# A change to a kernel

A Trainium2 kernel in raw Bass. Each change is traced through the code before it is run; then its result is given, and at the end why.

## The inputs

From the reference program:

~~~python
D_MODEL = 1024
BATCH = 1
SEQ = 512
DEPTH = 2
DEC_BATCH = 8
DEC_SEQ = 1
PAST_LEN = 4096
PAGE_SIZE = 128
D_MIX = D_MODEL
POOL_WIDTH = D_MIX // 4
POOL_WINDOWS = (2, 4, 8, 16)
POOL_GROUPS = len(POOL_WINDOWS)
POOL_GROUP_DIM = POOL_WIDTH // POOL_GROUPS
POOL_STATE = max(POOL_WINDOWS) - 1
MLSTM_WIDTH = D_MIX // 2
MLSTM_HEADS = 4
MLSTM_HEAD_DIM = MLSTM_WIDTH // MLSTM_HEADS
MLSTM_CHUNK = 128
GMLP_WIDTH = D_MIX // 4
GMLP_GROUPS = 4
GMLP_GROUP_DIM = GMLP_WIDTH // GMLP_GROUPS
GMLP_CHUNK = 128
D_IN = POOL_WIDTH + 4 * MLSTM_WIDTH + 2 * MLSTM_HEADS + 2 * GMLP_WIDTH
D_FF = 2816
N_EXPERTS = 8
TOP_K = 2
D_FF_EXPERT = 1408
PLE_DIM = 256
N_DENSE = (DEPTH + 1) // 2
N_MOE = DEPTH // 2
RMS_EPS = 1e-6
kernel_name = "hybrid_pool_mlstm_gmlp_decoder_step"
~~~

The reference program's inputs, by name, type and shape:

~~~text
x_prompt: float32 [1, 512, 1024]
x_sample: float32 [8, 1, 1024]
state_pool: float32 [2, 8, 15, 256]
state_mlstm_C: float32 [2, 8, 4, 128, 128]
state_mlstm_n: float32 [2, 8, 4, 128]
state_mlstm_m: float32 [2, 8, 4]
p_prompt: float32 [2, 1, 512, 256]
p_sample: float32 [2, 8, 1, 256]
norm_mix_pre: float32 [2, 1024]
norm_mix_post: float32 [2, 1024]
norm_ffn_pre: float32 [2, 1024]
norm_ffn_post: float32 [2, 1024]
norm_ple: float32 [2, 1024]
w_in: float32 [2, 1024, 2824]
pool_w: float32 [2, 4, 64, 64]
pool_scale: float32 [2, 256]
mlstm_b_i: float32 [2, 4]
mlstm_b_f: float32 [2, 4]
mlstm_norm_w: float32 [2, 512]
gmlp_norm_w: float32 [2, 256]
gmlp_ws: float32 [2, 4, 128, 128]
gmlp_bs: float32 [2, 4, 128]
w_out: float32 [2, 1024, 1024]
ffn_w_gate: float32 [1, 1024, 2816]
ffn_w_up: float32 [1, 1024, 2816]
ffn_w_down: float32 [1, 2816, 1024]
moe_router_w: float32 [1, 1024, 8]
moe_router_b: float32 [1, 8]
moe_w_gate: float32 [1, 8, 1024, 1408]
moe_w_up: float32 [1, 8, 1024, 1408]
moe_w_down: float32 [1, 8, 1408, 1024]
ple_w_gate: float32 [2, 1024, 1024]
ple_w_proj: float32 [2, 256, 1024]
~~~

## The kernel

This version passes the check below. Parts that the changes do not touch are left out, as marked.

~~~python
import concourse.bass as bass
from concourse import mybir
from contextlib import ExitStack
f32 = mybir.dt.float32
f32r = mybir.dt.float32r
u32 = mybir.dt.uint32
ACT = mybir.ActivationFunctionType
ALU = mybir.AluOpType
AXX = mybir.AxisListType.X
P = 128
DEPTH, DM, SEQ, NB = 2, 1024, 512, 8
TOK = SEQ + NB
HALF = TOK // 2
DC = DM // P
TT = SEQ // P
H, DH = 4, 128
NE, FS = 8, 1408
FCH = FS // P
KMAX = FCH
# ... lines 20 to 23 left out
PST = 15
D_IN = 2824
GATE_COL = 2304
GW = 36
Z_POOL, Z_Q, Z_K, Z_V, Z_GV, Z_GU, Z_O = 0, 2, 3, 4, 14, 16, 18
E_AT = (0, 512, 896, 1152)
WIN_P, WOUT_P, GU_P, DOWN_P, PLE_P = 11, 4, 11, 4, 8
LN_EXP_SET = 6
Y_ORDER, Y_PARTS = (0, 1, 6, 7, 2, 3, 4, 5), 8
P_AFTER = (4, 6)
CAP = 160
CAP2 = CAP - P
NSLOT = NE * CAP
SLICES = (2, 0)
RING = 10
E_SLABS = 2 * FCH + DC
def win_base(L):
    return 0 if L == 0 else ple_base(0) + PLE_P
def wout_base(L):
    return win_base(L) + WIN_P
def ffn_base(L):
    return wout_base(L) + WOUT_P
def ple_base(L):
    return ffn_base(L) + SLICES[L] * (GU_P + DOWN_P)
LAST_PAIR = ple_base(DEPTH - 1) + PLE_P - 1
MIX_PRE, MIX_POST, FFN_PRE, FFN_POST, PLE_PRE = range(5)
R_F, R_IG, R_M, R_EM, R_G, R_A = range(6)
C_ID, C_BLK, C_TRI, C_ONE, C_MEAN, C_MEANH, C_INVW, C_RC, C_VAL, C_SEL = 0, 128, 256, 384, 385, 386, 387, 389, 421, 426
NCONST = C_SEL + H * H
def build(nc, A, O):
    ctx = ExitStack()
    with ctx:
        def sb(name, shape, dt=f32):
            return ctx.enter_context(nc.sbuf_tensor(name, shape, dt))
        def sem(name):
            return ctx.enter_context(nc.semaphore(name))
        x = sb("x", [P, DC, TOK])
        zreg = sb("zreg", [P, 23 * TOK])
        xg = zreg[:, 8 * TOK:8 * TOK + 2 * DC * CAP].rearrange("p (a k t) -> p a k t", a=2, t=CAP)
        z = zreg[:, :].rearrange("p (c t) -> p c t", t=TOK)
# ... lines 64 to 76 stand in the diff
                nc.sbuf_tensor("h_lo", [P, DC, TOK], f32r) as h_lo:
            pass
        with nc.sbuf_tensor("y_hi", [P, DC, TOK], f32r) as y_hi, \
                nc.sbuf_tensor("y_lo", [P, DC, TOK], f32r) as y_lo:
            pass
        ra = sb("region_a", [P, 2 * DC * TOK])
        with nc.sbuf_tensor("gs", [P, FCH, CAP], f32) as gs:
            pass
        with nc.sbuf_tensor("gu", [P, FCH, TOK], f32) as gu, nc.sbuf_tensor("ring_more", [P, RING - 8, KMAX * P], f32) as ring_more:
            pass
        with nc.sbuf_tensor("htok", [P, 5, DM], f32) as htok:
            pass
        with nc.sbuf_tensor("rows", [H, 6, TOK], f32) as rows:
            pass
        with nc.sbuf_tensor("yrow", [P, 2, 2, DM], f32) as yrow, nc.sbuf_tensor("ctok", [P, 2, DM], f32) as ctok:
            pass
        with nc.sbuf_tensor("gu_hi", [P, FCH, TOK], f32r) as gu_hi, \
                nc.sbuf_tensor("gu_lo", [P, FCH, TOK], f32r) as gu_lo:
# ... lines 95 to 98 left out
        with nc.sbuf_tensor("p_hi", [P, 2, TOK], f32r) as p_hi, \
                nc.sbuf_tensor("p_lo", [P, 2, TOK], f32r) as p_lo:
            pass
        rc = sb("region_c", [P, 2, 2, EXT])
        with nc.sbuf_tensor("wlo", [P, 4, KMAX * P], f32r) as wlo, nc.sbuf_tensor("whi", [P, 4, KMAX * P], f32r) as whi:
# ... lines 104 to 106 left out
        ytb = sb("ytb", [P, 2, CAP])
        const = sb("const", [P, NCONST])
        cols = sb("cols", [P, 96])
        with nc.sbuf_tensor("ys1", [P, DM], f32) as ys1:
            pass
        gwf = sb("gwf", [P, DC * GW + 92])
        gwh = sb("gwh", [P, DC * GW + 92], f32r)
        gwl = sb("gwl", [P, DC * GW + 92], f32r)
        bdw = sb("bdw", [P, 2, P])
        gate_b = sb("gate_b", [H, 2, DEPTH])
# ... lines 117 to 173 left out
        gr, a = view(ry, heads_at, 2, TOK)
        vnt, a = view(ry, heads_at, 2, TT, P)
# ... lines 176 to 182 stand in the diff
            if n >= 8:
                return ring_more[:, n - 8]
            par, s = (first + n // 4) % 2, n // 2 % 2
            return wreg[:, 4 * (n % 2) + 2 * par + s]
# ... lines 187 to 189 left out
        one = const[:, C_ONE:C_ONE + 1]
        def bcol(c):
            return const[:, c:c + 1].to_broadcast([P, P])
        def pick(k, n, m=P):
            return const[0:k, n:n + 1].to_broadcast([k, m])
        def two(ap):
            return ap.rearrange("p (a b) -> p a b", b=HALF)
# ... lines 197 to 199 left out
        lin = ctx.enter_context(nc.psum_tensor("lin", [P, 4, 512], f32))
        aux = ctx.enter_context(nc.psum_tensor("aux", [P, 4, 512], f32))
        staged = [sem(f"staged{n}") for n in range(4)]
        hi_done, lo_done = sem("hi_done"), sem("lo_done")
        pe_slab = sem("pe_slab")
        pair_free = [sem("pair_free0"), sem("pair_free1")]
        x_in = [sem(f"x_in{n}") for n in range(4)]
        c_in, w_small = sem("c_in"), sem("w_small")
        setup_pool = sem("setup_pool")
        sq_ready, sq_used = sem("sq_ready"), sem("sq_used")
        r_ready = sem("r_ready")
# ... lines 211 to 217 stand in the diff
        m_out = sem("m_out")
        pool_win, pool_v, pool_y, pool_mm = sem("pool_win"), sem("pool_v"), sem("pool_y"), sem("pool_mm")
        g_sq, g_mean, g_r, g_vn, g_t, g_ev, g_mix, g_y = (
            sem(s) for s in ("g_sq", "g_mean", "g_r", "g_vn", "g_t", "g_ev", "g_mix", "g_y"))
        acol_t, acol_ok = sem("acol_t"), sem("acol_ok")
        st_k, st_den, st_d, st_num, st_mean, st_in, st_r, st_y = (
            sem(s) for s in ("st_k", "st_den", "st_d", "st_num", "st_mean", "st_in", "st_r", "st_y"))
        C_in = [sem("C_in0"), sem("C_in1")]
# ... lines 226 to 240 left out
        moe_done, act_out, dve_out = sem("moe_done"), sem("act_out"), sem("dve_out")
        xg_act, xg_dve, ys_act, ys_dve = sem("xg_act"), sem("xg_dve"), sem("ys_act"), sem("ys_dve")
        all_free, all_silu, all_gu = [sem("all_free0"), sem("all_free1")], sem("all_silu"), sem("all_gu")
        yx_t, y_stored, cb_a, cb_b, cb_t, cb_acc = (
            sem(s) for s in ("yx_t", "y_stored", "cb_a", "cb_b", "cb_t", "cb_acc"))
        y_back = [sem("y_back0"), sem("y_back1")]
        rw_lo, rt_lg, rt_max, rt_e, rt_gate, rt_t, rt_row, gb_mm, gb_ok = (
            sem(s) for s in ("rw_lo", "rt_lg", "rt_max", "rt_e", "rt_gate", "rt_t", "rt_row", "gb_mm", "gb_ok"))
# ... lines 249 to 257 stand in the diff
            else:
                first = 0
            if turns - first > 1:
                with eng.Fori(2 * first, 2 * turns, 2) as i:
                    for a in range(2):
                        body(i + (base + a), i + a, (par + a) % 2)
                done = 2 * turns
            else:
                done = 2 * first
            for i in range(done, pairs):
                body(base + i, i, (par + i) % 2)
        def y_from(k):
            return Z_POOL + k if k < 2 else Z_O + k - 2 if k < 6 else Z_GU + k - 6
        def z_in(eng, L, n):
            eng.wait_ge(pair_free[n % 2], win_base(L) + n // 2 + 1)
# ... lines 273 to 275 left out
        def kcs(phase):
            return {"win": (8, 8), "wout": (8, 8), "gu": (8, 8), "down": (11, 11), "ple": (8, 2)}[phase]
        @block.sync
        def _(sp):
# ... lines 280 to 288 left out
            def loads(base, pairs, par, srcs, kc):
                def body(q, i, par):
# ... lines 291 to 332 left out
        def _(pool):
# ... lines 334 to 346 left out
            pool.memset(epsc[:, :], EPS)
            pool.memset(bdw[:, :, :], 0.0)
# ... lines 349 to 355 stand in the diff
                    pool.wait_ge(ut_ready, N * DC + c + 1)
                    pool.tensor_tensor(x[:, c], x[:, c], ut[:, 1], ALU.add).then_inc(x_pool, 1)
            for L in range(DEPTH):
                if L:
                    pool.wait_ge(h_ready, DC * 3 * L)
# ... lines 361 to 428 left out
                for h in range(H):
                    hn = H * L + h
                    for i in range(TT):
# ... lines 432 to 434 left out
                        masked = pool.affine_select(out=at, in_=at, compare_op=ALU.is_ge, fill=0.0,
                                                    base=0, pattern=[[1, P]], channel_multiplier=-1)
# ... lines 437 to 464 left out
                pool.dma_start(O["new_gmlp_v_sample"][L], z[:, Z_GV:Z_GV + 2, SEQ:TOK]).then_inc(out_st, 16)
                for h in range(H - 1):
                    pool.wait_ge(sig_o, H * L + h + 1)
                    pool.wait_ge(hy, H * L + h + 1)
                    at = z[:, Z_O + h, 0:SEQ]
# ... lines 470 to 475 stand in the diff
                    for n in range(2):
                        half = yslot[NSLOT:NSLOT + 1, n * (DM // 2):(n + 1) * (DM // 2)]
# ... lines 478 to 481 left out
                pool.wait_ge(r_ready, 5 * L + 3)
# ... lines 483 to 521 left out
            pool.wait_ge(C_st, 16 * H * DEPTH)
        @block.tensor
        def _(pe):
            def mm(out, lhsT, rhs, start=True, stop=True):
                return nc.tensor.matmul(out, lhsT, rhs, start=start, stop=stop)
            pe.wait_ge(c_in, 32)
            def mean(N, c):
                pe.wait_ge(sq_ready, N * DC + c + 1)
# ... lines 530 to 538 stand in the diff
                pe.wait_ge(lo_done, q * 2 + (s + 1))
                if not (isinstance(q, int) and q == 0):
                    pe.wait_ge(pair_free[s], q)
                for k in ks:
                    whk, wlk = whi[:, w, k * P:(k + 1) * P], wlo[:, w, k * P:(k + 1) * P]
                    st, en = k == ks[0], k == ks[-1]
                    if ready is not None:
                        ready(k)
                    for a in range(2):
                        o = lin[:, 2 * s + a, 0:HALF]
                        mm(o, whk, two(rhs_hi[:, k])[:, a], st, False)
                        mm(o, whk, two(rhs_lo[:, k])[:, a], False, False)
# ... lines 551 to 563 stand in the diff
                    last = mm(out[:, b:b + 1], Cb[:, h % 2, b], z[:, Z_Q + 3 * h, SEQ + b:SEQ + b + 1])
                last.then_inc(cq_done, 1)
            def mixers(L, n):
# ... lines 567 to 650 left out
                if n == 20:
# ... lines 652 to 656 left out
                    for j in range(2):
                        pe.wait_ge(g_ev, 2 * L + j + 1)
                        for i in range(TT):
                            for g in range(2):
                                last = mm(aux[64 * g:64 * g + 64, 1 + j, i * P:(i + 1) * P], vnt[:, j, i, 64 * g:64 * g + 64], wmT[:, 2 * j + g, :])
# ... lines 662 to 692 stand in the diff
                            pe.wait_ge(r_ready, 5 * L + 3)
                        for t in range(TT):
                            nc.tensor.transpose(aux[:, 2 + c % 2, t * P:(t + 1) * P], ht[:, c % 2, t * P:(t + 1) * P], ident)
                        nc.tensor.transpose(aux[0:NB, c % 2, 0:P], ht[:, c % 2, SEQ:TOK], ident).then_inc(hx_t, 1)
                if L:
                    pe.wait_ge(h_ready, DC * (3 * L + 2))
# ... lines 699 to 802 left out
                    for t in range(5):
# ... lines 804 to 807 left out
                        for c in range(DC):
                            last = nc.tensor.transpose(lin[:, 2 * (t % 2) + c // 4, (c % 4) * P:(c % 4) * P + n],
                                                       ctok[0:n, t % 2, c * P:(c + 1) * P], ident[0:n, 0:n])
                        last.then_inc(cb_t, 1)
                    pe.wait_ge(cb_acc, 5)
# ... lines 813 to 830 stand in the diff
                return nc.scalar.activation(out, in_, ACT.Copy, **k)
            def split(q, par, s, kc):
# ... lines 833 to 839 stand in the diff
                    nc.scalar.activation(spare[:, :], epsc[:, :], table)
                par = base % 2 if par is None else par
                def pair(q, i, par, nxt):
                    for s in range(2):
# ... lines 844 to 850 stand in the diff
            for s in range(2):
                split(0, 0, s, DC)
            def square(N, c, src):
                if N or c >= 4:
                    act.wait_ge(sq_used, N * DC + max(c - 3, 0))
                nc.scalar.activation(two(sq[:, c % 4]), src, ACT.Square).then_inc(sq_ready, 1)
            def root(N):
                act.wait_ge(sq_used, (N + 1) * DC)
                nc.scalar.activation(two(rn), aux[:, 0:2, 0:HALF], ACT.Ln, bias=epsc[:, :])
                act.drain()
                nc.scalar.activation(rn, rn, ACT.Exp, scale=-0.5).then_inc(r_ready, 1)
# ... lines 862 to 864 left out
            def norm_x(N, ready=None):
                for c in range(DC):
                    if ready is not None:
# ... lines 868 to 880 stand in the diff
                        cp(htok[:, 0:TT, c * P:(c + 1) * P], aux[:, 2 + c % 2, :].rearrange("p (t d) -> p t d", d=P))
                        cp(htok[0:NB, TT, c * P:(c + 1) * P], aux[0:NB, c % 2, 0:P]).then_inc(hx_ok, 1)
            def rsqrt(out, in_, eps=True):
                if eps:
                    nc.scalar.activation(out, in_, ACT.Ln, bias=epsc[:, :])
                else:
                    nc.scalar.activation(out, in_, ACT.Ln)
# ... lines 888 to 893 stand in the diff
                    nc.scalar.activation(rows[:, R_G, SEQ:TOK], rows[:, R_G, SEQ:TOK], ACT.Exp)
                    nc.scalar.activation(rows[:, R_A, SEQ:TOK], rows[:, R_A, SEQ:TOK], ACT.Exp)
# ... lines 896 to 911 left out
                if h is not None:
# ... lines 913 to 922 left out
                    for i in range(TT):
                        nc.scalar.activation(E[:, E_AT[i]:E_AT[i] + SEQ - i * P], aux[:, 3, i * P:SEQ], ACT.Exp,
                                             bias=acol[:, i, h:h + 1]).then_inc(e_ready, 1)
                h = head_of(n, 7)
                if h is not None:
# ... lines 928 to 938 left out
                    if h:
                        act.wait_ge(cq_done, H * L + h)
                        cp(numS[:, h - 1, :], aux[:, 2, 132:140])
                    if h == H - 1:
# ... lines 943 to 948 stand in the diff
                    act.wait_ge(cq_done, H * (L + 1))
                    cp(numS[:, H - 1, :], aux[:, 0, 0:NB])
# ... lines 951 to 969 left out
                if n == 20:
# ... lines 971 to 977 left out
                    nc.scalar.activation(sqS[:, :, :], sqS[:, :, :], ACT.Exp, scale=-0.5).then_inc(st_r, 1)
            for L in range(DEPTH):
# ... lines 980 to 1010 stand in the diff
                        nc.scalar.activation(z[:, n], z[:, n], ACT.Exp, scale=-1.0).then_inc(sig_o, 1)
                act.wait_ge(pool_y, 2 * L + 2)
                for k in Y_ORDER:
# ... lines 1014 to 1020 left out
                def take_wout(s, q, i):
                    n = 2 * i + s
                    act.wait_ge(pe_slab, q * 2 + (s + 1))
                    square(5 * L + 1, n, lin[:, 2 * s:2 * s + 2, 0:HALF])
                    cp(two(acc[:, n]), lin[:, 2 * s:2 * s + 2, 0:HALF]).then_inc(pair_free[s], 1)
                    if n in P_AFTER:
                        j = P_AFTER.index(n)
                        act.wait_ge(p_in, 16 * (L + 1))
# ... lines 1029 to 1041 stand in the diff
                    cp(grow[:, 0:SEQ], aux[0:NE, 3, :])
                    act.drain()
                    cp(grow[:, SEQ:TOK], aux[0:NE, 2, 0:NB]).then_inc(rt_row, 1)
                    def slots_act(e, k):
                        act.wait_ge(xg_t, e * DC + (k + 1))
                        cp(xg[:, e % 2, k], aux[:, k % 2, 0:CAP]).then_inc(xg_act, 1)
# ... lines 1048 to 1096 left out
                    for t in range(5):
# ... lines 1098 to 1101 left out
                        cp(ctok[0:n, t % 2, :], yrow[0:n, t % 2, 0, :], scale=gwt[0:n, t, 0:1]).then_inc(cb_a, 1)
                    act.wait_ge(cb_acc, 5)
                else:
                    for e in range(SLICES[0]):
# ... lines 1106 to 1115 stand in the diff
                            act.wait_ge(pair_free[s], q + 1)
                            square(5 * L + 3, 2 * i + s, two(acc[:, 2 * i + s]))
                        if e == 0:
                            stream(b + GU_P, DOWN_P, kcs("down"), kcs("gu"), lambda s, q, i: None)
                        else:
                            stream(b + GU_P, DOWN_P, kcs("down"), kcs("ple"), square_acc, ACT.Ln)
                if L:
                    log_exp_table()
# ... lines 1124 to 1138 stand in the diff
                return nc.vector.tensor_tensor(out, a, b, op)
            def stt(out, a, s, b, op0, op1):
                return nc.vector.scalar_tensor_tensor(out=out, in0=a, scalar=s, in1=b, op0=op0, op1=op1)
            def split(q, par, s, kc):
                slot = 2 * par + s
# ... lines 1144 to 1150 stand in the diff
                        rest = take(s, q, i)
                        if rest and last:
                            rest()
                        if nxt:
# ... lines 1155 to 1164 stand in the diff
                scaled(0)
                for c in range(DC):
                    if c + 1 < DC:
                        if c:
                            dve.wait_ge(h_ready, N * DC + c)
                            if rows_too:
# ... lines 1171 to 1185 stand in the diff
                n = P if t < TT else NB
                dve.wait_ge(cb_t, t + 1)
                o = acc[:, :, t * P:t * P + n].rearrange("p (a c) t -> p a c t", a=2)
# ... lines 1189 to 1194 stand in the diff
                    nc.vector.tensor_tensor_scan(rows[:, R_M, 0:SEQ], rows[:, R_F, 0:SEQ], rows[:, R_IG, 0:SEQ], 0.0, ALU.add, ALU.max)
                    tt(rows[:, R_M, SEQ:TOK], tsm[:, :], rows[:, R_IG, SEQ:TOK], ALU.max).then_inc(gate_scan, 1)
# ... lines 1197 to 1286 left out
                if n == 21:
# ... lines 1288 to 1292 left out
                    tt(at, z[:, Z_Q + 3 * (H - 1), 0:SEQ], at, ALU.mult).then_inc(hy2, 1)
# ... lines 1294 to 1296 left out
            for n in range(4):
                dve.wait_ge(x_in[n], 16)
# ... lines 1299 to 1324 stand in the diff
                    tt(rwl[:, :, :], rwf[:, :, :], rwh[:, :, :].bitcast(f32), ALU.subtract).then_inc(rw_lo, 1)
                else:
# ... lines 1327 to 1378 left out
                if L:
# ... lines 1380 to 1447 left out
                    for t in range(5):
                        n = P if t < TT else NB
                        dve.wait_ge(cb_a, t + 1)
                        stt(ctok[0:n, t % 2, :], yrow[0:n, t % 2, 1, :], gwt[0:n, t, 1:2], ctok[0:n, t % 2, :], ALU.mult, ALU.add).then_inc(cb_b, 1)
# ... lines 1452 to 1454 left out
                else:
                    for e in range(SLICES[0]):
# ... lines 1457 to 1467 stand in the diff
                                   gu_hi[:, bass.ds(i, 1)].rearrange("p a t -> p (a t)").bitcast(f32), ALU.subtract).then_inc(gu_ok, 1)
                            return rest
                        def take_down0(s, q, i):
# ... lines 1471 to 1493 stand in the diff
        "ffn_w_up", "ffn_w_down", "moe_router_w", "moe_router_b", "moe_w_gate", "moe_w_up", "moe_w_down",
        "ple_w_gate", "ple_w_proj"]
# ... lines 1496 to 1501 left out
def kernel(**inputs):
# ... lines 1503 to 1515 left out
    for g, w in enumerate(WINDOWS):
        rows, j = slice(64 * (g % 2), 64 * (g % 2) + 64), g // 2
# ... lines 1518 to 1521 left out
        lead, (K, N) = w.shape[:-2], w.shape[-2:]
# ... lines 1523 to 1526 left out
    down = np.asarray(inputs["ffn_w_down"])[0]
    at = list(range(0, 256))
    for h in range(H):
        for first in (256, 768, 1280):
# ... lines 1531 to 1575 left out
~~~

## The check

Each version is built for the chip and then run in the instruction-level simulator with its race detector on. The run must end, and the outputs must be finite and agree with the reference within bounds. A version can fail by a data race, a semaphore race, a deadlock, NaN or inf, wrong values, a read of memory that it has not written, or a refusal by the build. The simulator fills memory that was never written with NaN and refuses most reads of bytes that still belong to an earlier tile.

## Change 1, to the kernel above

~~~diff
--- before.py
+++ after.py
@@ -64,13 +64,14 @@
         acc = z[:, 0:8]
         sq = z[:, 8:12]
         ht = z[:, 12:14]
-        rn = z[:, 14]
+        rn = z[:, 22]
         sg = z[:, 15]
         sg2 = zreg[:, 15 * TOK:15 * TOK + 2 * CAP].rearrange("p (a t) -> p a t", a=2)
         gt = z[:, 16]
         ut = z[:, 17:19]
         p_raw = z[:, 19:21]
-        gb = z[:, 22]
+        gb = z[:, 21]
+        sq_sum = z[:, 12]
         xs = zreg[:, 17 * TOK:17 * TOK + 2 * DM].rearrange("p (a c) -> p a c", c=DM)
         ys0 = zreg[:, 8 * TOK + 2 * DC * CAP:8 * TOK + 2 * DC * CAP + DM]
         with nc.sbuf_tensor("h_hi", [P, DC, TOK], f32r) as h_hi, \
@@ -176,7 +177,7 @@
         Cb, a = view(rb, 0, 2, NB, P)
         Ct, a = view(rb, a, NB, P)
         assert a <= 2 * (FCH - DC) * TOK
-        pst = zreg[:, 22 * TOK:22 * TOK + 2 * NB * PST].rearrange("p (j b r) -> p j b r", b=NB, r=PST)
+        pst = ytb[:, :, :].rearrange("p a b -> p (a b)")[:, 0:2 * NB * PST].rearrange("p (j b r) -> p j b r", b=NB, r=PST)
         first = wout_base(1) % 2
         def ring(n):
             n %= RING
@@ -211,7 +212,8 @@
         ht_ready, h_hi_ok, h_ready = sem("ht_ready"), sem("h_hi_ok"), sem("h_ready")
         ut_ready, x_dve, x_pool, ple_x = sem("ut_ready"), sem("x_dve"), sem("x_pool"), sem("ple_x")
         gw_in, gw_ok, gw_lo = sem("gw_in"), sem("gw_ok"), sem("gw_lo")
-        gates = sem("gates")
+        gates, gates_in = sem("gates"), sem("gates_in")
+        sg_ok, gt_ok = sem("sg_ok"), sem("gt_ok")
         gate_l1, gate_lf, gate_scan, gate_g, gate_em = (sem(s) for s in
                                                         ("gate_l1", "gate_lf", "gate_scan", "gate_g", "gate_em"))
         lay_in = sem("lay_in")
@@ -249,9 +251,9 @@
         out_st, y_st = sem("out_st"), sem("y_st")
         ctx.enter_context(nc.allow_non_contiguous_dma(reason="per-head rows and state columns are a few words each"))
         block = ctx.enter_context(nc.Block())
-        def pair_loop(eng, base, pairs, par, body, peel=False):
-            turns = (pairs - 1) // 2
-            if peel or isinstance(base, int) and base == 0:
+        def pair_loop(eng, base, pairs, par, body, peel=False, flat=False):
+            turns = 0 if flat else (pairs - 1) // 2
+            if not flat and (peel or isinstance(base, int) and base == 0):
                 for i in range(2):
                     body(base + i, i, (par + i) % 2)
                 first = 1
@@ -349,7 +351,6 @@
             pool.iota(topi[:, 0, :], pattern=[[1, NE]], base=0, channel_multiplier=0)
             pool.drain()
             pool.tensor_copy(iota8[:, :], topi[:, 0, :]).then_inc(setup_pool, 1)
-            pool.memset(ytb[:, :, :], 0.0)
             pool.memset(lg[:, :, :], 0.0)
             def add_x(N):
                 for c in range(1, DC, 2):
@@ -470,6 +471,8 @@
                     pool.tensor_tensor(at, z[:, Z_Q + 3 * h, 0:SEQ], at, ALU.mult).then_inc(hy2, 1)
                 if L == 0:
                     xflat = xslot.rearrange("(p r) c -> p r c", r=NSLOT // P)
+                    pool.memset(ytb[:, :, :], 0.0)
+                    pool.drain()
                     zeros = ytb[:, :, 0:P].rearrange("p a (b c) -> p a b c", b=1)[:, 0].to_broadcast([P, DM // P, P])
                     for n in range(NSLOT // P):
                         pool.dma_start(xflat[:, n].rearrange("p (a c) -> p a c", c=P), zeros).then_inc(x_zero, 16)
@@ -530,9 +533,23 @@
                 for a in range(2):
                     last = mm(aux[:, a, 0:HALF], bcol(C_MEAN), two(sq[:, c % 4])[:, a], c == 0, c == DC - 1)
                 last.then_inc(sq_used, 1)
+            def mean_of_sum(N):
+                pe.wait_ge(sq_used, N * DC + DC - 1)
+                for a in range(2):
+                    mm(aux[:, a, 0:HALF], bcol(C_MEAN), two(sq_sum)[:, a], True, False)
+                pe.wait_ge(sq_ready, N * DC + DC)
+                for a in range(2):
+                    last = mm(aux[:, a, 0:HALF], bcol(C_MEAN), two(sq[:, (DC - 1) % 4])[:, a], False, True)
+                last.then_inc(sq_used, 1)
             def norm(N):
                 for c in range(DC):
                     mean(N, c)
+            def new_h(N, means=None):
+                def ready(k):
+                    pe.wait_ge(h_ready, DC * N + k + 1)
+                    if means is not None and k:
+                        mean(means, k - 1)
+                return ready
             def slab(q, par, s, kc, rhs_hi, rhs_lo, order=None, ready=None):
                 ks = range(kc) if order is None else order
                 w = 2 * par + s
@@ -551,13 +568,16 @@
                     for a in range(2):
                         last = mm(lin[:, 2 * s + a, 0:HALF], wlk, two(rhs_hi[:, k])[:, a], False, en)
                 last.then_inc(pe_slab, 1)
-            def stream(base, pairs, kc, rhs, ready=None, after_slab=None, order=None):
+            def stream(base, pairs, kc, rhs, ready=None, after_slab=None, order=None, after_first=None, flat=False):
                 def body(q, i, par):
                     for s in range(2):
-                        slab(q, par, s, kc[s], *rhs[s], order, ready if isinstance(i, int) and i == 0 and s == 0 else None)
+                        first = isinstance(i, int) and i == 0 and s == 0
+                        slab(q, par, s, kc[s], *rhs[s], order, ready if first else None)
+                        if first and after_first is not None:
+                            after_first()
                         if after_slab is not None:
                             after_slab(2 * i + s)
-                pair_loop(pe, base, pairs, base % 2, body, peel=ready is not None)
+                pair_loop(pe, base, pairs, base % 2, body, peel=ready is not None, flat=flat)
             def read_state(L, h, out):
                 pe.wait_ge(cn_ready, H * L + h + 1)
                 for b in range(NB):
@@ -662,31 +682,33 @@
                         last.then_inc(g_mix, 1)
             hh, yy, gg, pp = (h_hi, h_lo), (y_hi, y_lo), (gu_hi, gu_lo), (p_hi, p_lo)
             for L in range(DEPTH):
-                norm(5 * L)
-                pe.wait_ge(gw_lo, L + 1)
-                for k in range(DC):
-                    pe.wait_ge(h_ready, DC * 3 * L + k + 1)
-                    gk = slice(k * GW, k * GW + P)
-                    for a in range(2):
-                        o = aux[:, 2 + a, 0:HALF]
-                        mm(o, gwh[:, gk], two(h_hi[:, k])[:, a], k == 0, False)
-                        mm(o, gwh[:, gk], two(h_lo[:, k])[:, a], False, False)
-                        last = mm(o, gwl[:, gk], two(h_hi[:, k])[:, a], False, k == DC - 1)
-                last.then_inc(gates, 1)
+                def gates_of():
+                    pe.wait_ge(gw_lo, L + 1)
+                    for k in range(DC):
+                        gk = slice(k * GW, k * GW + P)
+                        for a in range(2):
+                            o = aux[:, 2 + a, 0:HALF]
+                            mm(o, gwh[:, gk], two(h_hi[:, k])[:, a], k == 0, False)
+                            mm(o, gwh[:, gk], two(h_lo[:, k])[:, a], False, False)
+                            last = mm(o, gwl[:, gk], two(h_hi[:, k])[:, a], False, k == DC - 1)
+                    last.then_inc(gates, 1)
                 for n in range(2 * WIN_P):
                     q = win_base(L) + n // 2
-                    slab(q, q % 2, n % 2, DC, h_hi, h_lo)
+                    slab(q, q % 2, n % 2, DC, h_hi, h_lo, None, new_h(3 * L, None if L else 0) if n == 0 else None)
+                    if n == 0:
+                        if L:
+                            mean_of_sum(5 * L)
+                        else:
+                            mean(0, DC - 1)
+                        gates_of()
                     mixers(L, n)
-                def with_wout(n):
-                    if n:
-                        mean(5 * L + 1, n - 1)
-                stream(wout_base(L), WOUT_P, kcs("wout"), (yy, yy), after_slab=with_wout, order=Y_ORDER,
+                stream(wout_base(L), WOUT_P, kcs("wout"), (yy, yy), order=Y_ORDER,
                        ready=lambda k: pe.wait_ge(y_ok, Y_PARTS * L + Y_ORDER.index(k) + 1))
-                mean(5 * L + 1, DC - 1)
-                norm(5 * L + 2)
+                mean_of_sum(5 * L + 1)
                 if L:
+                    norm(5 * L + 2)
                     for c in range(DC):
-                        pe.wait_ge(ht_ready, DC * (3 * L + 1) + c + 1)
+                        pe.wait_ge(ht_ready, c + 1)
                         if c >= 2:
                             pe.wait_ge(hx_ok, c - 1)
                         else:
@@ -813,18 +835,17 @@
                 else:
                     for e in range(SLICES[0]):
                         b = ffn_base(0) + e * (GU_P + DOWN_P)
-                        stream(b, GU_P, kcs("gu"), (hh, hh), ready=(lambda k: pe.wait_ge(h_ready, DC + k + 1)) if e == 0 else None)
+                        if e == 0:
+                            stream(b, GU_P, kcs("gu"), (hh, hh), ready=new_h(1, 2), after_first=lambda: mean(2, DC - 1))
+                        else:
+                            stream(b, GU_P, kcs("gu"), (hh, hh))
                         pe.wait_ge(gu_ok, GU_P * (e + 1))
-                        if e == 0:
-                            stream(b + GU_P, DOWN_P, kcs("down"), (gg, gg))
-                        else:
-                            stream(b + GU_P, DOWN_P, kcs("down"), (gg, gg),
-                                   after_slab=lambda n: mean(5 * L + 3, n - 1) if n else None)
-                            mean(5 * L + 3, DC - 1)
+                        stream(b + GU_P, DOWN_P, kcs("down"), (gg, gg))
+                    mean_of_sum(3)
                 if L:
                     norm(5 * L + 3)
-                norm(5 * L + 4)
-                stream(ple_base(L), PLE_P, kcs("ple"), (hh, pp), ready=lambda k: pe.wait_ge(h_ready, DC * (3 * L + 2) + k + 1))
+                stream(ple_base(L), PLE_P, kcs("ple"), (hh, pp), ready=new_h(3 * L + 2, 5 * L + 4),
+                       after_first=lambda: mean(5 * L + 4, DC - 1), flat=True)
         @block.scalar
         def _(act):
             def cp(out, in_, **k):
@@ -833,7 +854,7 @@
                 slot = 2 * par + s
                 act.wait_ge(staged[slot], (q + (2 - par)) * 8)
                 cp(whi[:, slot, 0:kc * P], wst[:, slot, 0:kc * P]).then_inc(hi_done, 1)
-            def stream(base, pairs, kc, after, take, table=None, par=None):
+            def stream(base, pairs, kc, after, take, table=None, par=None, flat=False):
                 if table == ACT.Ln:
                     log_exp_table()
                 elif table is not None:
@@ -844,7 +865,7 @@
                         if nxt:
                             split(q + 1, 1 - par, s, nxt[s])
                         take(s, q, i)
-                pair_loop(act, base, pairs - 1, par, lambda q, i, par: pair(q, i, par, kc))
+                pair_loop(act, base, pairs - 1, par, lambda q, i, par: pair(q, i, par, kc), flat=flat)
                 pair(base + (pairs - 1), pairs - 1, (par + pairs - 1) % 2, after)
             act.wait_ge(setup_pool, 1)
             act.wait_ge(c_in, 32)
@@ -868,13 +889,19 @@
                         ready(c)
                     square(N, c, two(x[:, c]))
                 root(N)
+            def new_h(N, w, ready, means=None):
+                for c in range(DC):
+                    ready(c)
+                    cp(h_hi[:, c], x[:, c], scale=cols[:, w + c:w + c + 1]).then_inc(h_hi_ok, 1)
+                    if means is not None:
+                        square(means, c, two(x[:, c]))
             def added(N):
                 def wait(c):
                     act.wait_ge((x_dve, x_pool)[c % 2], N * DC // 2 + c // 2 + 1)
                 return wait
             def round_h(N, rows_too=False):
                 for c in range(DC):
-                    act.wait_ge(ht_ready, N * DC + c + 1)
+                    act.wait_ge(ht_ready, c + 1)
                     cp(h_hi[:, c], ht[:, c % 2]).then_inc(h_hi_ok, 1)
                     if rows_too:
                         act.wait_ge(hx_t, c + 1)
@@ -888,6 +915,18 @@
                 act.drain()
                 return nc.scalar.activation(out, out, ACT.Exp, scale=-0.5)
             def mixers(L, n):
+                if n == 0:
+                    act.wait_ge(gates_in, L + 1)
+                    if L == 0:
+                        act.wait_ge(w_small, 16 * 22)
+                    nc.scalar.activation(rows[:, R_IG], rows[:, R_IG], ACT.Identity, bias=gate_b[:, 0, L:L + 1])
+                    nc.scalar.activation(rows[:, R_F], rows[:, R_F], ACT.Identity, bias=gate_b[:, 1, L:L + 1])
+                    act.drain()
+                    nc.scalar.activation(rows[:, R_EM], rows[:, R_F], ACT.Abs)
+                    act.drain()
+                    nc.scalar.activation(rows[:, R_EM], rows[:, R_EM], ACT.Exp, scale=-1.0)
+                    act.drain()
+                    nc.scalar.activation(rows[:, R_EM], rows[:, R_EM], ACT.Ln, bias=one[0:H]).then_inc(gate_l1, 1)
                 if n == 3:
                     act.wait_ge(gate_g, L + 1)
                     nc.scalar.activation(rows[:, R_EM], rows[:, R_M], ACT.Exp, scale=-1.0)
@@ -943,6 +982,7 @@
                         cp(dS[:, :, :], aux[:, 2, 144:144 + H * NB].rearrange("p (h b) -> p h b", b=NB)).then_inc(st_d, 1)
                     cp(Cout[:, :], aux[:, 2, 0:P + 1]).then_inc(c_ev, 1)
                 if n == 17:
+                    z_in(act, L, Z_GV + 1)
                     for j in range(2):
                         nc.scalar.activation(gr[:, j], z[:, Z_GV + j], ACT.Square).then_inc(g_sq, 1)
                 if n == 18:
@@ -980,31 +1020,20 @@
                 act.wait_ge(gw_in, 32 * (L + 1))
                 cp(gwh[:, :], gwf[:, :]).then_inc(gw_ok, 1)
                 log_exp_table()
-                norm_x(5 * L, (lambda c: act.wait_ge(ple_x, DC * (L - 1) + c + 1)) if L else (lambda c: act.wait_ge(x_in[c // 2], 16)))
-                round_h(3 * L)
-                act.wait_ge(gates, L + 1)
-                if L == 0:
-                    act.wait_ge(w_small, 16 * 22)
-                nc.scalar.activation(two(rows[:, R_IG]), aux[0:H, 2:4, 0:HALF], ACT.Identity, bias=gate_b[:, 0, L:L + 1])
-                cp(two(rows[:, R_F]), aux[32:32 + H, 2:4, 0:HALF])
-                act.drain()
-                nc.scalar.activation(rows[:, R_F], rows[:, R_F], ACT.Identity, bias=gate_b[:, 1, L:L + 1])
-                act.drain()
-                nc.scalar.activation(rows[:, R_EM], rows[:, R_F], ACT.Abs)
-                act.drain()
-                nc.scalar.activation(rows[:, R_EM], rows[:, R_EM], ACT.Exp, scale=-1.0)
-                act.drain()
-                nc.scalar.activation(rows[:, R_EM], rows[:, R_EM], ACT.Ln, bias=one[0:H]).then_inc(gate_l1, 1)
+                if L:
+                    act.wait_ge(pe_slab, win_base(L) * 2)
+                    new_h(3 * L, 8 * L, lambda c: act.wait_ge(ple_x, DC * (L - 1) + c + 1))
+                    square(5 * L, DC - 1, two(x[:, DC - 1]))
+                else:
+                    new_h(0, 0, lambda c: act.wait_ge(x_in[c // 2], 16), 0)
+                root(5 * L)
                 for n in range(2 * WIN_P):
                     q, s = win_base(L) + n // 2, n % 2
                     split(q + 1, (q + 1) % 2, s, DC)
-                    act.wait_ge(pe_slab, q * 2 + (s + 1))
-                    if n < Z_O:
-                        cp(two(z[:, n]), lin[:, 2 * s:2 * s + 2, 0:HALF]).then_inc(pair_free[s], 1)
-                    else:
-                        nc.scalar.activation(two(z[:, n]), lin[:, 2 * s:2 * s + 2, 0:HALF], ACT.Exp, scale=-1.0).then_inc(pair_free[s], 1)
                     mixers(L, n)
                     if n >= Z_O:
+                        z_in(act, L, n)
+                        nc.scalar.activation(z[:, n], z[:, n], ACT.Exp, scale=-1.0)
                         act.drain()
                         nc.scalar.activation(z[:, n], z[:, n], ACT.Ln, bias=one)
                         act.drain()
@@ -1029,13 +1058,16 @@
                         cp(p_hi[:, j], p_raw[:, j]).then_inc(p_hi_ok, 1)
                 stream(wout_base(L), WOUT_P, kcs("wout"), None if L else kcs("gu"), take_wout)
                 root(5 * L + 1)
-                norm_x(5 * L + 2, added(2 * L))
                 act.wait_ge(m_out, 32 * (L + 1))
                 act.wait_ge(out_st, 16 * 4 * (L + 1))
                 act.wait_ge(c_out, 32 * H * (L + 1))
                 act.wait_ge(C_st, 16 * H * (L + 1))
-                round_h(3 * L + 1, L == 1)
+                if L == 0:
+                    new_h(1, 32, added(0), 2)
+                    root(2)
                 if L:
+                    norm_x(5 * L + 2, added(2 * L))
+                    round_h(3 * L + 1, True)
                     act.wait_ge(rt_max, 1)
                     nc.scalar.activation(gwt[:, :, 1], gwt[:, :, 1], ACT.Sigmoid).then_inc(rt_e, 1)
                     act.wait_ge(rt_t, 1)
@@ -1106,10 +1138,10 @@
                         b = ffn_base(0) + e * (GU_P + DOWN_P)
                         def take_gu0(s, q, i):
                             if s == 0:
-                                act.wait_ge(pe_slab, q * 2 + 1)
-                                nc.scalar.activation(two(sg), lin[:, 0:2, 0:HALF], ACT.Silu).then_inc(pair_free[0], 1)
+                                act.wait_ge(pair_free[0], q + 1)
+                                nc.scalar.activation(sg, sg, ACT.Silu).then_inc(sg_ok, 1)
                             else:
-                                act.wait_ge(pair_free[1], q + 1)
+                                act.wait_ge(gt_ok, i + (GU_P * e + 1))
                                 cp(gu_hi[:, bass.ds(i, 1)].rearrange("p a t -> p (a t)"), gt).then_inc(gu_hi_ok, 1)
                         stream(b, GU_P, kcs("gu"), kcs("down"), take_gu0, ACT.Silu)
                         def square_acc(s, q, i):
@@ -1124,15 +1156,16 @@
                     for c in range(DC):
                         square(5 * L + 3, c, two(acc[:, c]))
                 root(5 * L + 3)
-                norm_x(5 * L + 4, added(2 * L + 1))
-                round_h(3 * L + 2)
+                new_h(3 * L + 2, 64 + 8 * L, added(2 * L + 1), 5 * L + 4)
+                root(5 * L + 4)
                 def take_ple(s, q, i):
                     if s == 0:
-                        act.wait_ge(pe_slab, q * 2 + 1)
-                        if not (isinstance(i, int) and i == 0):
-                            act.wait_ge(pair_free[1], q)
-                        nc.scalar.activation(two(sg), lin[:, 0:2, 0:HALF], ACT.Sigmoid).then_inc(pair_free[0], 1)
-                stream(ple_base(L), PLE_P, kcs("ple"), kcs("win") if L < DEPTH - 1 else None, take_ple, ACT.Sigmoid)
+                        act.wait_ge(pair_free[0], q + 1)
+                        nc.scalar.activation(sg, sg, ACT.Sigmoid).then_inc(sg_ok, 1)
+                        if L == 0 and i:
+                            act.wait_ge(ple_x, i)
+                            square(5, i - 1, two(x[:, i - 1]))
+                stream(ple_base(L), PLE_P, kcs("ple"), kcs("win") if L < DEPTH - 1 else None, take_ple, ACT.Sigmoid, flat=True)
         @block.vector
         def _(dve):
             def tt(out, a, b, op):
@@ -1144,7 +1177,7 @@
                 dve.wait_ge(hi_done, q * 2 + (s + 1))
                 tt(wlo[:, slot, 0:kc * P], wst[:, slot, 0:kc * P], whi[:, slot, 0:kc * P].bitcast(f32),
                    ALU.subtract).then_inc(lo_done, 1)
-            def stream(base, pairs, kc, after, take, par=None):
+            def stream(base, pairs, kc, after, take, par=None, flat=False):
                 par = base % 2 if par is None else par
                 def pair(q, i, par, nxt, last=False):
                     for s in range(2):
@@ -1155,10 +1188,21 @@
                             split(q + 1, 1 - par, s, nxt[s])
                         if rest and not last:
                             rest()
-                pair_loop(dve, base, pairs - 1, par, lambda q, i, par: pair(q, i, par, kc))
+                pair_loop(dve, base, pairs - 1, par, lambda q, i, par: pair(q, i, par, kc), flat=flat)
                 pair(base + (pairs - 1), pairs - 1, (par + pairs - 1) % 2, after, True)
             def nothing(s, q, i):
                 pass
+            def add_squares(N, c):
+                if 1 <= c < DC - 1:
+                    dve.wait_ge(sq_ready, N * DC + c + 1)
+                    if c == 1:
+                        tt(sq_sum, sq[:, 0], sq[:, 1], ALU.add).then_inc(sq_used, 2)
+                    else:
+                        dve.wait_ge(sq_used, N * DC + c)
+                        tt(sq_sum, sq_sum, sq[:, c % 4], ALU.add).then_inc(sq_used, 1)
+            def low_h(N, w, c):
+                dve.wait_ge(h_hi_ok, N * DC + c + 1)
+                stt(h_lo[:, c], x[:, c], cols[:, w + c:w + c + 1], h_hi[:, c].bitcast(f32), ALU.mult, ALU.subtract).then_inc(h_ready, 1)
             def make_h(N, w, rows_too=False):
                 def scaled(c):
                     stt(ht[:, c % 2], x[:, c], cols[:, w + c:w + c + 1], rn, ALU.mult, ALU.mult).then_inc(ht_ready, 1)
@@ -1171,15 +1215,17 @@
                                 dve.wait_ge(hx_t, c)
                         scaled(c + 1)
                     dve.wait_ge(h_hi_ok, N * DC + c + 1)
-                    dve.wait_ge(ht_ready, N * DC + c + 1)
+                    dve.wait_ge(ht_ready, c + 1)
                     tt(h_lo[:, c], ht[:, c % 2], h_hi[:, c].bitcast(f32), ALU.subtract).then_inc(h_ready, 1)
-            def normed(N, w):
-                for c in range(DC + 1):
+            def normed(N, w, h=None):
+                for c in range(DC + 2):
+                    if h is not None and c >= 2:
+                        low_h(*h, c - 2)
                     if c < DC:
                         if N or c >= 2:
                             dve.wait_ge((x_dve, x_pool)[c % 2], N * DC // 2 + c // 2)
                         stt(ut[:, c % 2], acc[:, c], cols[:, w + c:w + c + 1], rn, ALU.mult, ALU.mult).then_inc(ut_ready, 1)
-                    if c % 2:
+                    if c % 2 and c < DC:
                         dve.wait_ge(ut_ready, N * DC + c)
                         tt(x[:, c - 1], x[:, c - 1], ut[:, 0], ALU.add).then_inc(x_dve, 1)
             def add_rows(t):
@@ -1189,6 +1235,10 @@
                 i = lin[:, 2 * (t % 2):2 * (t % 2) + 2, :].rearrange("p a (c t) -> p a c t", t=P)[:, :, :, 0:n]
                 tt(o, o, i, ALU.add).then_inc(cb_acc, 1)
             def mixers(L, n):
+                if n == 0:
+                    dve.wait_ge(gates, L + 1)
+                    tt(two(rows[:, R_IG]), aux[0:H, 2:4, 0:HALF], two(rn[0:H]), ALU.mult)
+                    tt(two(rows[:, R_F]), aux[32:32 + H, 2:4, 0:HALF], two(rn[32:32 + H]), ALU.mult).then_inc(gates_in, 1)
                 if n == 1:
                     dve.wait_ge(gate_lf, L + 1)
                     nc.vector.tensor_tensor_scan(rows[:, R_G, 0:SEQ], rows[:, R_F, 0:SEQ], rows[:, R_A, 0:SEQ], 0.0, ALU.add, ALU.add)
@@ -1299,26 +1349,33 @@
             for L in range(DEPTH):
                 dve.wait_ge(gw_ok, L + 1)
                 tt(gwl[:, :], gwf[:, :], gwh[:, :].bitcast(f32), ALU.subtract).then_inc(gw_lo, 1)
-                dve.wait_ge(r_ready, 1 + 5 * L)
-                make_h(3 * L, 8 * L)
+                for c in range(DC):
+                    low_h(3 * L, 8 * L, c)
                 for n in range(2 * WIN_P):
                     q, s = win_base(L) + n // 2, n % 2
                     split(q + 1, (q + 1) % 2, s, DC)
+                    dve.wait_ge(pe_slab, q * 2 + (s + 1))
+                    dve.wait_ge(r_ready, 1 + 5 * L)
+                    tt(two(z[:, n]), lin[:, 2 * s:2 * s + 2, 0:HALF], two(rn), ALU.mult).then_inc(pair_free[s], 1)
                     mixers(L, n)
                 for i, k in enumerate(Y_ORDER):
                     dve.wait_ge(y_hi_ok, Y_PARTS * L + i + 1)
                     tt(y_lo[:, k], z[:, y_from(k)], y_hi[:, k].bitcast(f32), ALU.subtract).then_inc(y_ok, 1)
                 def lo_of_p(s, q, i):
                     n = 2 * i + s
+                    add_squares(5 * L + 1, n - 1)
                     if n in P_AFTER:
                         j = P_AFTER.index(n)
                         dve.wait_ge(p_hi_ok, 2 * L + j + 1)
                         tt(p_lo[:, j], p_raw[:, j], p_hi[:, j].bitcast(f32), ALU.subtract).then_inc(p_ok, 1)
                 stream(wout_base(L), WOUT_P, kcs("wout"), None if L else kcs("gu"), lo_of_p)
                 dve.wait_ge(r_ready, 1 + 5 * L + 1)
-                normed(2 * L, 16 + 8 * L)
-                dve.wait_ge(r_ready, 1 + 5 * L + 2)
-                make_h(3 * L + 1, 32 + 8 * L, L == 1)
+                if L == 0:
+                    normed(0, 16, (1, 32))
+                else:
+                    normed(2 * L, 16 + 8 * L)
+                    dve.wait_ge(r_ready, 1 + 5 * L + 2)
+                    make_h(3 * L + 1, 32 + 8 * L, True)
                 if L == 0:
                     nc.vector.tensor_copy(rwh[:, :, :], rwf[:, :, :])
                     dve.drain()
@@ -1457,11 +1514,15 @@
                         b = ffn_base(0) + e * (GU_P + DOWN_P)
                         def take_gu0(s, q, i):
                             if s == 0:
+                                dve.wait_ge(pe_slab, q * 2 + 1)
+                                dve.wait_ge(r_ready, 3)
+                                tt(two(sg), lin[:, 0:2, 0:HALF], two(rn), ALU.mult).then_inc(pair_free[0], 1)
                                 return
+                            dve.wait_ge(pe_slab, q * 2 + 2)
+                            dve.wait_ge(sg_ok, i + (GU_P * e + 1))
+                            tt(two(gt), two(sg), lin[:, 2:4, 0:HALF], ALU.mult).then_inc(pair_free[1], 1)
                             dve.drain()
-                            dve.wait_ge(pe_slab, q * 2 + 2)
-                            dve.wait_ge(pair_free[0], q + 1)
-                            tt(two(gt), two(sg), lin[:, 2:4, 0:HALF], ALU.mult).then_inc(pair_free[1], 1)
+                            tt(gt, gt, rn, ALU.mult).then_inc(gt_ok, 1)
                             def rest():
                                 dve.wait_ge(gu_hi_ok, i + (GU_P * e + 1))
                                 tt(gu_lo[:, bass.ds(i, 1)].rearrange("p a t -> p (a t)"), gt,
@@ -1471,23 +1532,29 @@
                             dve.wait_ge(pe_slab, q * 2 + (s + 1))
                             o = acc[:, bass.ds(i * 2 + s, 1)].rearrange("p a (b c) -> p (a b) c", c=HALF)
                             tt(o, o, lin[:, 2 * s:2 * s + 2, 0:HALF], ALU.add).then_inc(pair_free[s], 1)
+                            if e == SLICES[0] - 1:
+                                add_squares(3, 2 * i + s - 1)
                         stream(b, GU_P, kcs("gu"), kcs("down"), take_gu0)
                         stream(b + GU_P, DOWN_P, kcs("down"), kcs("gu") if e == 0 else kcs("ple"), take_down0)
                 dve.wait_ge(r_ready, 1 + 5 * L + 3)
-                normed(2 * L + 1, 48 + 8 * L)
-                dve.wait_ge(r_ready, 1 + 5 * L + 4)
-                make_h(3 * L + 2, 64 + 8 * L)
+                normed(2 * L + 1, 48 + 8 * L, (3 * L + 2, 64 + 8 * L))
                 def take_ple(s, q, i):
+                    done = SLICES[0] * GU_P + PLE_P * L + i
                     if s == 0:
+                        if L == 0:
+                            add_squares(5, i - 2)
+                        dve.wait_ge(pe_slab, q * 2 + 1)
+                        dve.wait_ge(r_ready, 1 + 5 * L + 4)
+                        tt(two(sg), lin[:, 0:2, 0:HALF], two(rn), ALU.mult).then_inc(pair_free[0], 1)
                         return
-                    dve.drain()
                     dve.wait_ge(pe_slab, q * 2 + 2)
-                    dve.wait_ge(pair_free[0], q + 1)
+                    dve.wait_ge(sg_ok, done + 1)
                     tt(two(gt), two(sg), lin[:, 2:4, 0:HALF], ALU.mult).then_inc(pair_free[1], 1)
                     dve.drain()
-                    xd = x[:, bass.ds(i, 1)].rearrange("p a t -> p (a t)")
-                    tt(xd, xd, gt, ALU.add).then_inc(ple_x, 1)
-                stream(ple_base(L), PLE_P, kcs("ple"), kcs("win") if L < DEPTH - 1 else None, take_ple)
+                    tt(x[:, i], x[:, i], gt, ALU.add).then_inc(ple_x, 1)
+                stream(ple_base(L), PLE_P, kcs("ple"), kcs("win") if L < DEPTH - 1 else None, take_ple, flat=True)
+                if L == 0:
+                    add_squares(5, DC - 2)
 _INS = ["x_prompt", "x_sample", "state_pool", "state_mlstm_C", "state_mlstm_n", "state_mlstm_m", "p_prompt", "p_sample",
         "norm_mix_pre", "norm_mix_post", "norm_ffn_pre", "norm_ffn_post", "norm_ple", "w_in", "pool_w", "pool_scale",
         "mlstm_b_i", "mlstm_b_f", "mlstm_norm_w", "gmlp_norm_w", "gmlp_ws", "gmlp_bs", "w_out", "ffn_w_gate",
~~~

### Trace

1. The hunks in order.
 - `rn` moves from z[14] to z[22], `gb` from z[22] to z[21], and `sq_sum` is new on z[12].
 - `pst` moves from z[22] into `ytb`.
 - New semaphores are `gates_in`, `sg_ok`, `gt_ok`.
 - `pair_loop` gets `flat`.
 - The Pool memset of `ytb` moves from setup to the L == 0 block before the `x_zero` DMAs.
 - PE gets `mean_of_sum`, `new_h`, `after_first` and `gates_of` after slab 0.
 - ACT gets an unnormalised `new_h`. Its lin evacuation in win goes away, gate work moves to mixers(0), and a `z_in` appears at n == 17.
 - DVE gets `add_squares` and `low_h`. It now evacuates win, gu and ple with a multiply by `rn`.

2. Sum of squares, N = 1. `add_squares` gives `sq_used` +2 at c = 1 and +1 for c = 2..6, so 8+7 = 15. `mean_of_sum(1)` waits for 1*8+7 = 15, then adds one: 16, which `root(1)` wants. ACT square c = 4 waits for 9, and the +2 comes after slots 0 and 1 are read. c = 6 waits for 11, given once c = 2 has read slot 2. The counts close.

3. Are the indices of `add_squares` Python numbers? wout and down have 4 pairs. ACT and DVE loop over 3, turns = 1, `turns - first > 1` is false, so every i is static. ple has `flat=True`, turns = 0, static. gu does use Fori, but only in wait values and `bass.ds`. Closed.

4. N = 5 across the layers. ACT squares c = i-1 at i = 1..7, waiting for `ple_x` i. DVE adds c = i-2 at turn i, needing 40+i-1 squares, made by ACT in turn i-1 after an earlier `ple_x`. c = 6 follows the stream, square 7 comes in L = 1, and `mean_of_sum(5)` waits for 47. No cycle.

5. `rn` lifetime. `root(2)` writes z[22] after `sq_used` 24, which needs x[7] updated, hence all reads of `rn` in `normed(0)`. Win writes only z[0..21]. `root(5)` needs `ple_x` 8, after the last ple read of `rn`. Closed.

6. h. `new_h(1)` overwrites region_a after `root(1)`, which needs square 7 of the last wout slab. `new_h(3)` waits `pe_slab` for 2*win_base(1), so all ple slabs have been read. `low_h(c-2)` at c = 2 needs x[0], added at c = 1; no deadlock. `h_ready` still gains 8 per norm. `ht_ready` is now used by one norm only, and all its waits use c+1.

7. Gates. DVE reads aux partitions 0:4 and 32:36 with one PSUM and one SBUF operand, starting in the same quadrant for the second. The increment of `gates_in` sits on the later of two DVE instructions. Legal operands.

8. Waits that left with the removed block. The ACT win loop lost `act.wait_ge(pe_slab, q * 2 + (s + 1))`. What else did that line order? ACT `split` is printed whole: it waits `staged[slot]`, then `cp(whi[:, slot, ...])`. Slot is 2*par+s, so the split of pair q+1 overwrites the `whi` slot that PE slab (q-1, s) reads. Before, ACT had waited for that slab two iterations earlier, while evacuating it.

9. By hand, L = 0.
 - n = 0: ACT splits (1,0) into slot 2, then mixers(0) waits `gates_in` 1. DVE gives it after `gates`, so slab n = 0 is finished.
 - n = 1: ACT splits (1,1) into slot 3. No printed mixers branch for n = 1.
 - n = 2: split (2,0) into slot 0. Slab 0 is done, as above.
 - n = 3: split (2,1) into slot 1, before mixers(3). Slab n = 1 reads `whi` slot 1, and PE issues it after `gates_of`. ACT's last known fact is `gates_in` 1, which does not cover slab n = 1.

10. Does `staged[1]` close it? It reports that the load of `wst` slot 1 has landed. The last reader of `wst` slot 1 under that name is DVE's lo split of pair 0, counted by `lo_done` before the loop. Reuse of `wst` needs at least that count; whether it also needs the completion of the PE slab, the printed lines do not show. The SP wait is among the left-out lines; a wait there on `pe_slab` would order the copy. The printed lines give no path from slab n = 1 to the ACT copy.

11. Is the same hole present in gu and ple? In gu ACT waits `pair_free[0]` q+1 and `gt_ok`, both after slabs of q. In ple s == 1 waits nothing, but s == 0 waits `pair_free[0]` q+1, given by DVE after slab (q,0), so slab (q-1,1) is done, since the Trainium skill (TensorE page) states that matmuls complete in program order. DVE's `wlo` split in win follows its own `pe_slab` wait. Only the ACT copies in win lack such a line.

12. `pst` in `ytb`. Width 2*8*15 = 240 of 320 words, so it fits. Who orders the L = 1 load of `pst` after the `x_zero` DMAs that read `ytb`? Before, `ytb` kept zeros then and `pst` lay elsewhere. The diff adds no wait on `x_zero`; the load and its waits are left out. The Trainium skill (DMA page) names the completion semaphore as the ordering that a kernel author has, and no printed line waits on `x_zero`, so as far as the printed lines show this stays a second open place of the same kind.

13. `z_in(act, L, Z_GV + 1)` at n = 17 covers z[14] too, DVE being one in-order queue (Trainium skill, VectorE state page). For n >= 18 `z_in` precedes the in-place Exp, and n = 21 also covers all PE reads of h before `y_hi` overwrites them. Closed.

14. Weighing. Arithmetic, semaphore counts and buffer lifetimes hold. The riskiest place is the ACT write of `whi` slot 1 at n = 3 against PE's read in slab n = 1, whose only order was the removed `pe_slab` wait. The reuse of `ytb` is second. Both would be met as unordered accesses before any value is compared. An SP wait in the left-out lines could close the first, so the forecast of a data race is not certain.

Verdict before the run: it fails with a data race (chance of passing: 36 in 100).

### Result

The version passed the check. It also gave the right result on a Trainium2 chip.

## Why change 1 passed

A near version deadlocked:

~~~text
DeadlockException: Deadlock detected!
simulate(): machine quiescent with 7 timeline(s) still parked — deadlock:
  Core 0: ACT waits for DVE, DVE waits for ACT.
  The program has branches, so an instruction said to be still to come may never run.
  Core 0: ACT is stuck at I-12781 (EventSemaphore, just before kernel.py:1021): gates_in (Sem130) is 0 and must be >= 1. DVE I-14584 (TensorTensor, kernel.py:1172) would add 1, but comes 4 instructions after I-14578, where DVE is stuck; 1 more instruction would add to it.
[cut]
~~~

From that version to this one:

~~~diff
--- before.py
+++ after.py
@@ -916,4 +916,16 @@
                 return nc.scalar.activation(out, out, ACT.Exp, scale=-0.5)
             def mixers(L, n):
+                if n == 0:
+                    act.wait_ge(gates_in, L + 1)
+                    if L == 0:
+                        act.wait_ge(w_small, 16 * 22)
+                    nc.scalar.activation(rows[:, R_IG], rows[:, R_IG], ACT.Identity, bias=gate_b[:, 0, L:L + 1])
+                    nc.scalar.activation(rows[:, R_F], rows[:, R_F], ACT.Identity, bias=gate_b[:, 1, L:L + 1])
+                    act.drain()
+                    nc.scalar.activation(rows[:, R_EM], rows[:, R_F], ACT.Abs)
+                    act.drain()
+                    nc.scalar.activation(rows[:, R_EM], rows[:, R_EM], ACT.Exp, scale=-1.0)
+                    act.drain()
+                    nc.scalar.activation(rows[:, R_EM], rows[:, R_EM], ACT.Ln, bias=one[0:H]).then_inc(gate_l1, 1)
                 if n == 3:
                     act.wait_ge(gate_g, L + 1)
@@ -1016,16 +1028,4 @@
                     new_h(0, 0, lambda c: act.wait_ge(x_in[c // 2], 16), 0)
                 root(5 * L)
-                act.wait_ge(gates_in, L + 1)
-                if L == 0:
-                    act.wait_ge(w_small, 16 * 22)
-                nc.scalar.activation(rows[:, R_IG], rows[:, R_IG], ACT.Identity, bias=gate_b[:, 0, L:L + 1])
-                act.drain()
-                nc.scalar.activation(rows[:, R_F], rows[:, R_F], ACT.Identity, bias=gate_b[:, 1, L:L + 1])
-                act.drain()
-                nc.scalar.activation(rows[:, R_EM], rows[:, R_F], ACT.Abs)
-                act.drain()
-                nc.scalar.activation(rows[:, R_EM], rows[:, R_EM], ACT.Exp, scale=-1.0)
-                act.drain()
-                nc.scalar.activation(rows[:, R_EM], rows[:, R_EM], ACT.Ln, bias=one[0:H]).then_inc(gate_l1, 1)
                 for n in range(2 * WIN_P):
                     q, s = win_base(L) + n // 2, n % 2
~~~

The easiest place to break is the start of the win loop, where ACT and DVE each need the other. DVE's turn n = 0 runs `split(q + 1, ...)` first. For pair 1 that waits `hi_done` at `q * 2 + (s + 1)` = 3, while the setup splits of pair 0 give only 2. Only later in that turn does `mixers(L, 0)` raise `gates_in`. ACT's split of (1,0) supplies the third `hi_done`.

In this version ACT's turn 0 is `split(q + 1, ...)`, then `mixers(L, n)`, whose `n == 0` branch waits `gates_in`. So `hi_done` 3 comes before ACT can block. `gates` needs only slab 0 and `gates_of`, and slab 0 uses pair 0, already split.

The near version put `act.wait_ge(gates_in, L + 1)` after `root(5 * L)`, ahead of the loop. Its message says `gates_in` is 0 with ACT waiting, and that the DVE TensorTensor I-14584, which would add 1, comes 4 instructions after I-14578, where DVE is stuck. That place is likely the `hi_done` wait of the first split; the message does not name its semaphore. `pe_slab` 1 and `r_ready` 1 were obtainable without ACT going further. The rule comes from the code, confirmed by the message: each engine's stream runs in order, so a wait must not precede the increment its producer needs.

The trace in hindsight. The forecast was wrong. Steps 8 to 10 and 14 took the removed `act.wait_ge(pe_slab, q * 2 + (s + 1))` for the only printed order between a PE slab and the next ACT write of `whi`; steps 10 and 14 left open only an SP wait in the left-out lines. Step 11 said that only the win copies lack such a line. That is false: in the starting kernel the down stream with e == 0 passes `lambda s, q, i: None` on ACT, so its splits of later pairs overwrite `whi` with no wait but `staged[slot]`, and that kernel passes. This shows that `staged` very likely carries the PE order too, and it was printed before the run.

Step 9 set down ACT's split before its `gates_in` wait, yet never asked whether DVE could reach the increment. The real closure was in those lines.

Step 12 left `pst` in `ytb` as a second suspect. The passing version shows no such fault in the simulator, and its chip result was right. Steps 2 to 5 recount correctly.

To carry over. When a change makes one engine wait on another inside paired split loops, check that every split increment the other engine needs first is issued before the new wait. Before calling a removed wait the only order, look for a path in the passing kernel that already runs without it.
